# Hybrid pooling and short-convolution gated block with gated FFN

A Trainium2 kernel in Tile, and a series of changes to it. Each change is traced through the code, then its result is given.

The kernel streams weight chunks by DMA into `wraw`, splits each into `hi` and `lo` float32r parts on ScalarE and VectorE, and multiplies with three products per block on TensorE. It forms the pooled branch and the short convolution per 128-channel tile. The convolution output, gate, output and FFN products are then run by `group`, which mixes plain blocks (four "c" banks) with Strassen blocks (four "q" banks called `prods`, drained into four `e` tiles). Activations live in tags "a", "x", "b" and "xp" with 20, 8, 12 and 16 slots, and the rows in `s_rows`, `h_rows` and `a_rows` are turned into matmul operands by TensorE transposes through "q" banks. Tile places all semaphores, so what remains to be got right is the slot counts, the order of first writes within a tag, and the SBUF total.

## The reference

~~~python
import jax, jax.numpy as jnp
from jax import lax
import numpy as np
D_MODEL = 2048
BATCH = 1
SEQ = 256
DEPTH = 1
N_META = 16
POOL_WIDTH = D_MODEL
POOL_WINDOWS = (2, 4, 8, 16)
N_POOL_GROUPS = len(POOL_WINDOWS)
POOL_GROUP = POOL_WIDTH // N_POOL_GROUPS
CONV_WIDTH = D_MODEL
CONV_K = 3
N_BRANCHES = 2
FFN_HIDDEN = ((8 * D_MODEL // 3 + 255) // 256) * 256
IN_PROJ_WIDTH = POOL_WIDTH + 3 * CONV_WIDTH + N_BRANCHES * D_MODEL
EPS = 1e-6
kernel_name = "hybrid_pool_shortconv_gated_block"
def rms_norm(x, g):
    xf = x.astype(jnp.float32)
    y = xf * lax.rsqrt(jnp.mean(xf * xf, axis=-1, keepdims=True) + EPS)
    return (y * g.astype(jnp.float32)).astype(x.dtype)
def causal_multiscale_pool(u):
    b, l, _ = u.shape
    ug = u.reshape(b, l, N_POOL_GROUPS, POOL_GROUP).astype(jnp.float32)
    c = jnp.concatenate([jnp.zeros((b, 1, N_POOL_GROUPS, POOL_GROUP), jnp.float32),
                         jnp.cumsum(ug, axis=1)], axis=1)
    t1 = jnp.arange(1, l + 1, dtype=jnp.float32)
    outs = []
    for gi, w in enumerate(POOL_WINDOWS):
        cg = c[:, :, gi]
        c_lag = jnp.pad(cg, ((0, 0), (w - 1, 0), (0, 0)))[:, :l]
        win_sum = cg[:, 1:] - c_lag
        count = jnp.minimum(t1, jnp.float32(w))[None, :, None]
        outs.append(win_sum / count - ug[:, :, gi])
    return jnp.stack(outs, axis=2).astype(u.dtype)
def causal_depthwise_conv(v, w):
    l = v.shape[1]
    vp = jnp.pad(v, ((0, 0), (CONV_K - 1, 0), (0, 0)))
    return sum(w[k][None, None, :] * vp[:, k:k + l] for k in range(CONV_K))
def setup_inputs(seed: int = 0) -> dict:
    key = jax.random.key(seed)
    ks = jax.random.split(key, 16)
    f32 = jnp.float32
    nrm = lambda k, shape, scale: jax.random.normal(k, shape, f32) * scale
    return {
        "x": nrm(ks[0], (BATCH, SEQ, D_MODEL), 1.0),
        "meta_tokens": nrm(ks[1], (N_META, D_MODEL), 1.0),
        "norm_mix_g": 1.0 + nrm(ks[2], (D_MODEL,), 0.02),
        "w_in": nrm(ks[3], (D_MODEL, IN_PROJ_WIDTH), D_MODEL ** -0.5),
        "b_gate": nrm(ks[4], (N_BRANCHES * D_MODEL,), 0.02),
        "pool_w": nrm(ks[5], (N_POOL_GROUPS, POOL_GROUP, POOL_GROUP), POOL_GROUP ** -0.5),
        "pool_scale": 1.0 + nrm(ks[6], (POOL_WIDTH,), 0.02),
        "conv_w": nrm(ks[7], (CONV_K, CONV_WIDTH), CONV_K ** -0.5),
        "conv_out_w": nrm(ks[8], (CONV_WIDTH, D_MODEL), CONV_WIDTH ** -0.5),
        "w_o": nrm(ks[9], (D_MODEL, D_MODEL), D_MODEL ** -0.5),
        "norm_ffn_g": 1.0 + nrm(ks[10], (D_MODEL,), 0.02),
        "w_gate_up": nrm(ks[11], (D_MODEL, 2 * FFN_HIDDEN), D_MODEL ** -0.5),
        "w_down": nrm(ks[12], (FFN_HIDDEN, D_MODEL), FFN_HIDDEN ** -0.5),
        "norm_final_g": 1.0 + nrm(ks[13], (D_MODEL,), 0.02),
    }
def reference(x, meta_tokens, norm_mix_g, w_in, b_gate, pool_w, pool_scale, conv_w,
              conv_out_w, w_o, norm_ffn_g, w_gate_up, w_down, norm_final_g):
    b = x.shape[0]
    meta = jnp.broadcast_to(meta_tokens[None].astype(x.dtype), (b, N_META, D_MODEL))
    h = jnp.concatenate([meta, x], axis=1)
    splits = np.cumsum([POOL_WIDTH, CONV_WIDTH, CONV_WIDTH, CONV_WIDTH, D_MODEL]).tolist()
    for _ in range(DEPTH):
        hn = rms_norm(h, norm_mix_g)
        proj = hn @ w_in
        u, gb_in, gc_in, v_in, ga_lin, gbr_lin = jnp.split(proj, splits, axis=-1)
        pooled = causal_multiscale_pool(u)
        y_a = jnp.einsum("blgc,gcd->blgd", pooled, pool_w).reshape(b, -1, POOL_WIDTH)
        y_a = y_a * pool_scale
        y_b = (gb_in * causal_depthwise_conv(gc_in * v_in, conv_w)) @ conv_out_w
        gates = jax.nn.sigmoid(jnp.concatenate([ga_lin, gbr_lin], axis=-1) + b_gate)
        g_a, g_b = jnp.split(gates, 2, axis=-1)
        h = h + (g_a * y_a + g_b * y_b) @ w_o
        hn = rms_norm(h, norm_ffn_g)
        gate, up = jnp.split(hn @ w_gate_up, 2, axis=-1)
        h = h + (jax.nn.silu(gate) * up) @ w_down
    out = rms_norm(h, norm_final_g)
    return out[:, N_META:]
_drawn_inputs = setup_inputs
def setup_inputs(seed=0):
    import zlib
    import numpy as np
    out = dict(_drawn_inputs(seed))
    spreads = {}
    factors = {'norm_mix_g': 2.862,
     'b_gate': 8.0,
     'pool_scale': 26.689,
     'norm_ffn_g': 14.405,
     'norm_final_g': 7.683}
    for name, (base, spread) in spreads.items():
        noise = np.random.default_rng([zlib.crc32(name.encode()), seed]).standard_normal(out[name].shape)
        drawn = base * np.exp(spread * noise) if base else spread * noise
        out[name] = __import__('jax').numpy.asarray(drawn.astype(out[name].dtype))
    for name, factor in factors.items():
        out[name] = (out[name] * factor).astype(out[name].dtype)
    return out
~~~

## The kernel

This version passes the check below.

~~~python
from contextlib import ExitStack
import concourse.bass as bass
import concourse.tile as tile
from concourse import mybir
from concourse._compat import with_exitstack
from concourse.masks import make_identity
F32 = mybir.dt.float32
F32R = mybir.dt.float32r
AF = mybir.ActivationFunctionType
ALU = mybir.AluOpType
PSUM = bass.MemoryType.PSUM
P = 128
D = 2048
KT = D // P
NMETA = 16
SEQ = 256
T = NMETA + SEQ
HALO = 2
NH = SEQ + HALO
WINDOWS = (2, 4, 8, 16)
GT = KT // len(WINDOWS)
FF = 5632
FT = FF // P
EPS = 1e-6
CH = 8
HEAD = CH // 2
RAWS = 5
RING = 3
BW = 4
BC = BW * P
NC = D // BC
NB = SEQ // P
FC = FF // BC
C_GMIX, C_CONV, C_GFFN = 0, 16, 64
NCONST = 80
CPAD = 96
SPAD = 60
TPAD = 320
T0 = TPAD - T
@with_exitstack
def block_kernel(ctx: ExitStack, tc: tile.TileContext, xT, xn, gfin, consts, spread, weights, out):
    nc = tc.nc
    one = ctx.enter_context(tc.tile_pool(name="one", bufs=1))
    apool = ctx.enter_context(tc.tile_pool(name="apool", bufs=1))
    wraw = ctx.enter_context(tc.tile_pool(name="wraw", bufs=RAWS))
    whi = ctx.enter_context(tc.tile_pool(name="whi", bufs=RING))
    wlo = ctx.enter_context(tc.tile_pool(name="wlo", bufs=RING))
    ps = ctx.enter_context(tc.tile_pool(name="ps", bufs=4, space=PSUM))
    scope = ExitStack()
    bpool = scope.enter_context(tc.tile_pool(name="bpool", bufs=KT - 2 * MIXED))
    spool = scope.enter_context(tc.tile_pool(name="spool", bufs=KT))
    early = ExitStack()
    tmp = early.enter_context(tc.tile_pool(name="tmp", bufs=1))
    cst = one.tile([P, CPAD], F32, name="cst")
    xall = one.tile([P, KT, T], F32, name="xall", tag="stream")
    ones = one.tile([P, P], F32, name="ones")
    ident = one.tile([P, P], F32, name="ident")
    nc.scalar.dma_start(out=cst[:, :NCONST], in_=consts)
    nc.vector.memset(ones, 1.0)
    def col(base, j):
        return cst[:, base + j : base + j + 1]
    state = {"tile": 0, "loaded": 0, "cut": 0, "ready": 0, "bank": 0}
    def bank(tag=None):
        if tag is None:
            tag = "qc"[state["bank"] % 2]
            state["bank"] += 1
        return ps.tile([P, 512], F32, name="acc", tag=tag, bufs=4)
    def ring(name, n=SEQ):
        return tmp.tile([P, n], F32, name=name, tag="ring", bufs=10)
    def keep(name, slot):
        return tmp.tile([P, NH], F32, name=name, tag=f"keep{slot}")
    dummy = bank()
    for _ in range(WARM):
        nc.tensor.matmul(out=dummy[:, :P], lhsT=ones, rhs=ones, start=True, stop=True)
    make_identity(nc, ident)
    raws = {}
    n_chunks = weights.shape[0]
    def load(c, eng=None, parts=1):
        raw = wraw.tile([P, CH * P], F32, name="raw")
        step = CH * P // parts
        for s in range(0, CH * P, step):
            (eng or nc.sync).dma_start(out=raw[:, s : s + step], in_=weights[c, :, s : s + step])
        raws[c] = raw
    jobs, held_tiles, splits = job_list(n_chunks), [], {}
    homes = [whi], [wlo]
    def part(j):
        used = [sum(1 for _, h in held_tiles if h == i) for i in range(len(homes[0]))]
        i = used.index(min(used))
        assert used[i] < RING
        held_tiles.append((j, i))
        return [home[i].tile([P, CH * P], F32R, name=n) for home, n in zip(homes, ("hi", "lo"))]
    def cut(hi, lo, raw):
        nc.scalar.copy(out=hi, in_=raw)
        nc.vector.tensor_tensor(out=lo, in0=raw, in1=hi, op=ALU.subtract)
    def split_weights(j, parts=1):
        kind, c = jobs[j]
        if kind == 1:
            raw = raws.pop(c)
            hi, lo = part(j)
            step = CH * P // parts
            for s in range(0, CH * P, step):
                q = slice(s, s + step)
                cut(hi[:, q], lo[:, q], raw[:, q])
            splits[j] = hi, lo
        else:
            r0, r1_ = raws.pop(c), raws.pop(c + 1)
            b12, b11, b22, b21 = r0[:, :BC], r0[:, BC:], r1_[:, :BC], r1_[:, BC:]
            ta = sums.tile([P, 2 * BC], F32, name="ta")
            td = sums.tile([P, 2 * BC], F32, name="td")
            (ah, al), (bh, bl), (ch, cl), (dh, dl) = [part(j) for _ in range(4)]
            nc.vector.tensor_tensor(out=ta[:, :BC], in0=b11, in1=b12, op=ALU.add)
            cut(bh[:, :BC], bl[:, :BC], b11)
            nc.vector.tensor_tensor(out=ta[:, BC:], in0=b12, in1=b22, op=ALU.add)
            nc.vector.tensor_tensor(out=td[:, :BC], in0=ta[:, :BC], in1=b22, op=ALU.add)
            nc.vector.tensor_tensor(out=td[:, BC:], in0=td[:, :BC], in1=b21, op=ALU.add)
            cut(ah, al, ta)
            cut(dh, dl, td)
            cut(ch, cl, r1_)
            splits[j] = {"b11": (bh[:, :BC], bl[:, :BC]),
                         "t1": (ah[:, :BC], al[:, :BC]), "t3": (ah[:, BC:], al[:, BC:]),
                         "t2": (dh[:, :BC], dl[:, :BC]), "t4": (dh[:, BC:], dl[:, BC:]),
                         "b22": (ch[:, :BC], cl[:, :BC]), "b21": (ch[:, BC:], cl[:, BC:])}
        state["ready"] = j + 1
        state["cut"] = c + (1 if kind == 1 else 2)
    def advance(j):
        held_tiles[:] = [h for h in held_tiles if h[0] >= j]
        splits.pop(j - 1, None)
        while True:
            while state["loaded"] < min(state["cut"] + RAWS, n_chunks):
                load(state["loaded"])
                state["loaded"] += 1
            r = state["ready"]
            if r == len(jobs) or len(held_tiles) + jobs[r][0] > RING * len(homes[0]):
                return
            split_weights(r)
    def next_tile():
        c, i = divmod(state["tile"], CH)
        if i == 0:
            advance(c)
        state["tile"] += 1
        hi, lo = splits[c]
        return hi[:, i * P : (i + 1) * P], lo[:, i * P : (i + 1) * P]
    def next_block():
        c, i = divmod(state["tile"], CH)
        assert i % BW == 0
        if i == 0:
            advance(c)
        state["tile"] += BW
        hi, lo = splits[c]
        return hi[:, i * P : (i + BW) * P], lo[:, i * P : (i + BW) * P]
    def mm_rows(p, a, b, block, first, last):
        hi, lo = block
        t = slice(a.shape[-1] - SEQ + b * P, a.shape[-1] - SEQ + (b + 1) * P)
        nc.tensor.matmul(out=p, lhsT=a[:, 0, t], rhs=hi, start=first, stop=False)
        nc.tensor.matmul(out=p, lhsT=a[:, 0, t], rhs=lo, start=False, stop=False)
        nc.tensor.matmul(out=p, lhsT=a[:, 1, t], rhs=hi, start=False, stop=last)
    def rows(acts):
        ps_ = [bank() for _ in range(NB)]
        for k, a in enumerate(acts):
            blk = next_block()
            for b in range(NB):
                mm_rows(ps_[b], a, b, blk, k == 0, k == len(acts) - 1)
        return ps_
    def mm_pair(p, a, off, first, last):
        hi, lo = next_tile()
        nc.tensor.matmul(out=p, lhsT=hi, rhs=a[:, :, off : off + SEQ], start=first, stop=False)
        nc.tensor.matmul(out=p[:, :SEQ], lhsT=lo, rhs=a[:, 0, off : off + SEQ], start=False, stop=last)
    def mm_flat(p, a, off, n, first, last):
        hi, lo = next_tile()
        p = p[:, :n]
        nc.tensor.matmul(out=p, lhsT=hi, rhs=a[:, 0, off : off + n], start=first, stop=False)
        nc.tensor.matmul(out=p, lhsT=hi, rhs=a[:, 1, off : off + n], start=False, stop=False)
        nc.tensor.matmul(out=p, lhsT=lo, rhs=a[:, 0, off : off + n], start=False, stop=last)
    def pair(rhs, off=0):
        p = bank()
        for i, a in enumerate(rhs):
            mm_pair(p, a, off, i == 0, i == len(rhs) - 1)
        return p
    def flat(rhs, off, n):
        p = bank()
        for i, a in enumerate(rhs):
            mm_flat(p, a, off, n, i == 0, i == len(rhs) - 1)
        return p
    def join(p):
        b = ring("b")
        nc.scalar.copy(out=b, in_=p[:, SEQ : 2 * SEQ])
        t = ring("t")
        nc.vector.tensor_tensor(out=t, in0=p[:, :SEQ], in1=b, op=ALU.add)
        return t
    def binary(o, a, b, op=ALU.mult):
        nc.vector.tensor_tensor(out=o, in0=a, in1=b, op=op)
        return o
    def split(dst, src, scale=None):
        n = src.shape[-1]
        hi, lo = dst[:, 0, :n], dst[:, 1, :n]
        if scale is None:
            nc.scalar.copy(out=hi, in_=src)
            nc.vector.tensor_tensor(out=lo, in0=src, in1=hi, op=ALU.subtract)
        else:
            nc.scalar.activation(out=hi, in_=src, func=AF.Copy, scale=scale)
            nc.vector.scalar_tensor_tensor(out=lo, in0=src, scalar=scale, in1=hi, op0=ALU.mult, op1=ALU.subtract)
        return dst[:, :, :n]
    def wide(src, scale=None):
        return split(spool.tile([P, 2, TPAD], F32R, name="xp", tag="xp")[:, :, T0:], src, scale)
    slots = {"a": 20, "x": 8}
    def slot(tag, shape, dt=F32):
        if tag == "b":
            return bpool.tile(shape, dt, name="zact", tag="b")
        if tag == "s":
            return spool.tile(shape, dt, name="hp", tag="xp")
        return apool.tile(shape, dt, name="act", tag=tag, bufs=slots[tag])
    def narrow(src, tag):
        return split(slot(tag, [P, 2, SEQ], F32R), src)
    def turn(src, make, tag=None):
        for j in range(0, BW, 2):
            p = bank(tag)
            for i in range(2):
                for b in range(NB):
                    q = i * SEQ + b * P
                    nc.tensor.transpose(out=p[:, q : q + P], in_=src[b][:, (j + i) * P : (j + i + 1) * P], identity=ident)
            make(j // 2, p)
    def forms_of(*t):
        return {f"a{b + 1}{i + 1}": tuple(t[i][:, h, t[i].shape[-1] - SEQ + b * P :][:, :P] for h in range(2))
                for i in range(2) for b in range(NB)}
    def pair_forms(p, tile_of, strassen, g=(None, None), spare="x"):
        if not strassen:
            t = [split(tile_of([P, 2, SEQ]), p[:, i * SEQ : (i + 1) * SEQ], g[i]) for i in range(2)]
            return forms_of(*t)
        f, d = [slot(spare, [P, 4, P]) for _ in range(2)]
        if g[0] is None:
            nc.scalar.copy(out=f, in_=p)
        else:
            for i in range(2):
                nc.scalar.activation(out=f[:, 2 * i : 2 * i + 2, :], in_=p[:, i * SEQ : (i + 1) * SEQ], func=AF.Copy,
                                     scale=g[i])
        binary(d[:, 0], f[:, 1], f[:, 3], ALU.subtract)
        binary(d[:, 2], f[:, 0], f[:, 1], ALU.subtract)
        binary(d[:, 1], d[:, 0], f[:, 0], ALU.subtract)
        binary(d[:, 3], f[:, 2], d[:, 1], ALU.add)
        forms = {}
        for names, src in zip(FORMS, (f, d)):
            hi, lo = tile_of([P, 4, P]), tile_of([P, 4, P])
            cut(hi, lo, src)
            forms.update({n: (hi[:, i, :], lo[:, i, :]) for i, n in enumerate(names)})
        return forms
    def add_square(acc, src, first):
        if first:
            nc.scalar.activation(out=acc, in_=src, func=AF.Square)
            return
        sq = ring("sq", src.shape[-1])
        nc.scalar.activation(out=sq, in_=src, func=AF.Square)
        binary(acc, acc, sq, ALU.add)
    def rsqrt(r, ms, sd, y, y2, m2):
        nc.scalar.activation(out=sd, in_=ms, func=AF.Sqrt)
        nc.vector.reciprocal(out=y, in_=sd)
        nc.vector.tensor_tensor(out=y2, in0=y, in1=y, op=ALU.mult)
        nc.vector.scalar_tensor_tensor(out=m2, in0=ms, scalar=-0.5, in1=y2, op0=ALU.mult, op1=ALU.mult)
        nc.vector.scalar_tensor_tensor(out=r, in0=m2, scalar=1.5, in1=y, op0=ALU.add, op1=ALU.mult)
    def mean(o, p):
        nc.vector.tensor_scalar(out=o, in0=p, scalar1=1.0 / D, scalar2=EPS, op0=ALU.mult, op1=ALU.add)
    def rstd(acc, n, name):
        tot = bank()
        nc.tensor.matmul(out=tot[:, :n], lhsT=ones, rhs=acc, start=True, stop=True)
        ms = ring("ms", n)
        mean(ms, tot[:, :n])
        r = tmp.tile([P, n], F32, name=name)
        rsqrt(r, ms, ring("sd", n), ring("y", n), ring("y2", n), ring("m2", n))
        return r
    def square_sum(n, name):
        return tmp.tile([P, n], F32, name=name, tag="ssq")
    xsp = []
    heads = [bank() for _ in range(HEAD)]
    w0 = WINDOWS[0]
    for c in range(KT * HEAD // CH):
        k0 = c * CH // HEAD
        k1 = k0 + CH // HEAD
        parts = 2 if c == 0 else 1
        if c == 0:
            for k in range(k0, k1):
                nc.sync.dma_start(out=xall[:, k : k + 1, :], in_=xT[:, k : k + 1, :])
        else:
            nc.sync.dma_start(out=xall[:, k0:k1, :], in_=xT[:, k0:k1, :])
        load(c, nc.scalar if c == 0 else None, parts)
        state["loaded"] = c + 1
    for c in range(KT * HEAD // CH):
        k0 = c * CH // HEAD
        k1 = k0 + CH // HEAD
        xsp += [wide(xall[:, k, :], col(C_GMIX, k)) for k in range(k0, k1)]
        held_tiles.clear()
        split_weights(c, 2 if c == 0 else 1)
        for k in range(k0, k1):
            for m in range(HEAD):
                cc, i = divmod(state["tile"], CH)
                state["tile"] += 1
                hi, lo = splits[cc]
                hi, lo = hi[:, i * P : (i + 1) * P], lo[:, i * P : (i + 1) * P]
                p, a, f, last = heads[m][:, : SEQ + w0], xsp[k], NMETA - w0, k == KT - 1
                nc.tensor.matmul(out=p, lhsT=hi, rhs=a[:, 0, f:], start=k == 0, stop=False)
                nc.tensor.matmul(out=p, lhsT=hi, rhs=a[:, 1, f:], start=False, stop=False)
                nc.tensor.matmul(out=p, lhsT=lo, rhs=a[:, 0, f:], start=False, stop=last)
    acc1 = square_sum(T, "acc1")
    for k in range(KT):
        add_square(acc1, xall[:, k, :], k == 0)
    pooled = []
    def pool(j, p, r):
        w = WINDOWS[j // GT]
        n = SEQ + w
        u = binary(ring("u", n), p[:, :n], r[:, T - n :])
        s, lo, d = u, 0, 1
        while d < w:
            nxt = ring("win", n)
            nc.vector.tensor_tensor(out=nxt[:, lo + d :], in0=s[:, lo + d :], in1=s[:, lo : n - d], op=ALU.add)
            s, lo, d = nxt, lo + d, 2 * d
        pl = ring("pl")
        nc.vector.scalar_tensor_tensor(out=pl, in0=s[:, w:], scalar=1.0 / w, in1=u[:, w:],
                                       op0=ALU.mult, op1=ALU.subtract)
        pooled.append(narrow(pl, "a"))
    w = WINDOWS[HEAD // GT]
    p = flat(xsp, NMETA - w, SEQ + w)
    r1 = rstd(acc1, T, "r1")
    for j in range(HEAD):
        pool(j, heads[j], r1)
    pool(HEAD, p, r1)
    for j in range(HEAD + 1, KT):
        w = WINDOWS[j // GT]
        pool(j, flat(xsp, NMETA - w, SEQ + w), r1)
    yp = {}
    for c in range(NC):
        sp = slot("b", [P, BC])
        nc.gpsimd.dma_start(out=sp, in_=spread[:, 2, c * BC : (c + 1) * BC])
        for b, p in enumerate(rows(pooled[c * GT : (c + 1) * GT])):
            yp[b, c] = binary(slot("a", [P, BC]), p, sp)
    rh, rs = r1[:, T - NH :], r1[:, NMETA:]
    xf, zf = [], []
    def unite_x(m):
        xm = slot("x", [P, BC])
        for i in range(2):
            nc.scalar.copy(out=xm[:, i * SEQ : (i + 1) * SEQ], in_=xall[:, 2 * m + i, NMETA:])
        xf.append(pair_forms(xm, lambda shape: slot("ax"[m % 2], shape, F32R), True))
    for j in range(KT):
        gc = binary(keep("gc", 0), flat(xsp, NMETA - HALO, NH)[:, :NH], rh)
        v = binary(ring("v", NH), flat(xsp, NMETA - HALO, NH)[:, :NH], rh)
        q = binary(ring("q", NH), gc, v)
        y = ring("c0")
        nc.scalar.activation(out=y, in_=q[:, :SEQ], func=AF.Copy, scale=col(C_CONV, j))
        for i in (1, 2):
            o = ring("c1") if i == 1 else keep("cv", 1)[:, :SEQ]
            nc.vector.scalar_tensor_tensor(out=o, in0=q[:, i : i + SEQ], scalar=col(C_CONV + i * KT, j), in1=y,
                                           op0=ALU.mult, op1=ALU.add)
            y = o
        g = binary(ring("g"), join(pair(xsp, NMETA)), rs)
        x = xall[:, j, NMETA:]
        nc.vector.scalar_tensor_tensor(out=x, in0=x, scalar=col(C_GMIX, j), in1=rs, op0=ALU.mult, op1=ALU.mult)
        if j >= KT // 2 and j % 4 == 0 and len(xf) < MIXED:
            unite_x(len(xf))
        if j % 2 == 0:
            zm = slot("x", [P, BC])
        binary(zm[:, j % 2 * SEQ : (j % 2 + 1) * SEQ], g, y)
        if j % 2:
            united = j // 2 < MIXED
            zf.append(pair_forms(zm, lambda shape: slot("a" if united else "b", shape, F32R), united))
    early.close()
    xf += [forms_of(*[wide(xall[:, k, :]) for k in (2 * m, 2 * m + 1)]) for m in range(MIXED, KT // 2)]
    for homes_, n in zip(homes, ("whi2", "wlo2")):
        homes_.append(scope.enter_context(tc.tile_pool(name=n, bufs=RING)))
    sums = scope.enter_context(tc.tile_pool(name="sums", bufs=1))
    tmr = scope.enter_context(tc.tile_pool(name="tmr", bufs=1))
    sf, s_rows = {}, {}
    def turn_s(c, tag=None):
        def make(m, p):
            m += 2 * c
            sf[m] = pair_forms(p, lambda shape: slot("a", shape, F32R), m // 2 == NC // 2)
        turn(s_rows.pop(c), make, tag)
    state["job"] = state["tile"] // CH
    plans = iter([plan for *_, plan in groups()])
    def take():
        j = state["job"]
        advance(j)
        state["job"] += 1
        return splits[j]
    def mm3(p, a, w, first, last):
        (ah, al), (wh, wl) = a, w
        nc.tensor.matmul(out=p, lhsT=ah, rhs=wh, start=first, stop=False)
        nc.tensor.matmul(out=p, lhsT=ah, rhs=wl, start=False, stop=False)
        nc.tensor.matmul(out=p, lhsT=al, rhs=wh, start=False, stop=last)
    def group(forms, late, held=0, home="x"):
        plan = next(plans)
        plain = {k: bank("c") for k in ("11", "12", "21", "22")}
        prods = {k: bank("q") for k in ("p1", "p5", "p6", "p7")}
        banks = {**plain, **prods}
        count = {k: 0 for k in banks}
        n_s = sum(s for _, s in plan)
        total = {k: n_s for k in prods}
        total.update({k: 2 * (len(plan) - n_s) + (n_s if k != "22" else -2 * held) for k in plain})
        def add(key, a, w):
            count[key] += 1
            mm3(banks[key], a, w, count[key] == 1, count[key] == total[key])
        def plain_step(f, k, w, keys):
            for key in keys:
                b, c = int(key[0]), int(key[1]) - 1
                add(key, f[f"a{b}{k + 1}"], [x[:, c * BC : (c + 1) * BC] for x in w])
        extra, kept = None, []
        for i, (m, s) in enumerate(plan):
            if m in late:
                late.pop(m)()
            if s:
                w = take()
                for key, a, b in UNIT:
                    add(key, forms[m][a], w[b])
            else:
                for k in range(2):
                    w = take()
                    if i < len(plan) - held:
                        plain_step(forms[m], k, w, ("11", "12", "21", "22"))
                    else:
                        kept.append((forms[m], k, w))
            if s and all(not x for _, x in plan[i + 1 :]):
                e = {k: slot(home, [P, BC]) for k in plain}
                nc.scalar.copy(out=e["11"], in_=prods["p1"])
                binary(e["12"], prods["p6"], e["11"], ALU.add)
                binary(e["21"], prods["p7"], e["12"], ALU.add)
                binary(e["12"], prods["p5"], e["12"], ALU.subtract)
                binary(e["22"], prods["p5"], e["21"], ALU.subtract)
                extra = e
        return plain, extra, kept, plain_step
    ys = one.tile([P, NB, D], F32, name="ys", tag="stream")
    def places(plain, g):
        for key in plain:
            b, cb = int(key[0]) - 1, 2 * g + int(key[1]) - 1
            yield key, b, cb, slice(cb * BC, (cb + 1) * BC)
    for g in range(NC // 2):
        plain, e, _, _ = group(zf, {})
        for key, b, cb, q in places(plain, g):
            binary(ys[:, b, q], plain[key], e[key], ALU.add)
    for g in range(NC // 2):
        late = {6: lambda: [turn_s(c, "q") for c in range(NC // 2)]} if g else {}
        gates = []
        for i in range(2):
            bias = []
            for cb in (2 * g, 2 * g + 1):
                bias.append(slot("b", [P, BC]))
                nc.gpsimd.dma_start(out=bias[-1], in_=spread[:, i, cb * BC : (cb + 1) * BC])
            plain, e, _, _ = group(xf, late, home="b")
            for key, b, cb, q in places(plain, g):
                binary(e[key], plain[key], e[key], ALU.add)
                binary(e[key], e[key], bias[cb - 2 * g], ALU.add)
                nc.scalar.activation(out=e[key], in_=e[key], func=AF.Sigmoid)
            for key, b, cb, q in places(plain, g):
                binary(e[key], e[key], ys[:, b, q] if i else yp[b, cb])
            gates.append(e)
        for key, b, cb, q in places(plain, g):
            s_rows.setdefault(cb, []).append(binary(gates[1][key], gates[1][key], gates[0][key], ALU.add))
    hn = one.tile([P, NB, D], F32, name="hn", tag="stream")
    nc.gpsimd.dma_start(out=hn, in_=xn)
    sq2 = one.tile([P, NB, NC], F32, name="sq2")
    st2 = one.tile([P, NB, SPAD], F32, name="st2")
    hf, h_rows = {}, {}
    def h_rows_of(c):
        h_rows[c] = []
        for b in range(NB):
            r = slot("x", [P, BC])
            nc.scalar.activation(out=r, in_=hn[:, b, c * BC : (c + 1) * BC], func=AF.Copy, scale=st2[:, b, 1:2])
            h_rows[c].append(r)
    def turn_h(c, tag=None):
        def make(m, p):
            m += 2 * c
            hf[m] = pair_forms(p, lambda shape: slot("b" if m < 2 else "s", shape, F32R), m < STRASSEN,
                               [col(C_GFFN, 2 * m + i) for i in range(2)], "s")
        turn(h_rows.pop(c), make, tag)
    for g in range(NC // 2):
        if g == 0:
            late = {NC: lambda: [turn_s(c, "q") for c in range(NC // 2, NC)]}
        else:
            late = {KT // 2 - 2: lambda: [(h_rows_of(i), turn_h(i, "q")) for i in range(2)]}
        plain, e, _, _ = group(sf, late)
        for key in plain:
            b, cb = int(key[0]) - 1, 2 * g + int(key[1]) - 1
            h = hn[:, b, cb * BC : (cb + 1) * BC]
            binary(h, h, e[key], ALU.add)
        for key in plain:
            b, cb = int(key[0]) - 1, 2 * g + int(key[1]) - 1
            h = hn[:, b, cb * BC : (cb + 1) * BC]
            binary(h, plain[key], h, ALU.add)
            junk = tmr.tile([P, BC], F32, name="junk", tag="row", bufs=2)
            nc.scalar.activation(out=junk, in_=h, func=AF.Square, accum_out=sq2[:, b, cb : cb + 1])
        if g == 0:
            for b in range(NB):
                ms, s, sd = [st2[:, b, i : i + 1] for i in range(3)]
                binary(ms, sq2[:, b, 0:1], sq2[:, b, 1:2], ALU.add)
                mean(sd, ms)
                nc.scalar.activation(out=sd, in_=sd, func=AF.Sqrt)
                nc.vector.reciprocal(out=s, in_=sd)
    h_rows_of(2)
    h_rows_of(NC - 1)
    for b in range(NB):
        ms, s, sd, rest, r, y, y2, m2, sq = [st2[:, b, i : i + 1] for i in range(9)]
        binary(ms, ms, sq2[:, b, 2:3], ALU.add)
        binary(ms, ms, sq2[:, b, 3:4], ALU.add)
        mean(ms, ms)
        rsqrt(r, ms, sq, y, y2, m2)
        binary(rest, s, sd)
        nc.vector.tensor_scalar(out=rest, in0=rest, scalar1=-1.0, scalar2=2.0, op0=ALU.mult, op1=ALU.add)
        binary(rest, rest, sd)
        binary(rest, rest, r)
    a_rows = {}
    def turn_a(c, af, m0):
        def make(m, p):
            af[m0 + m] = pair_forms(p, lambda shape: slot(next(order), shape, F32R), m0 + m < 2, spare="s")
        order = af["order"]
        turn(a_rows.pop(c), make, "q")
    def gate_up(c, late):
        plain, e, _, _ = group(hf, late)
        rest = [st2[:, b, 3:4] for b in range(NB)]
        out_ = []
        for b in range(NB):
            g, u = e[f"{b + 1}1"], e[f"{b + 1}2"]
            binary(g, plain[f"{b + 1}1"], g, ALU.add)
            sg = tmr.tile([P, BC], F32, name="sg", tag="row", bufs=2)
            nc.scalar.activation(out=sg, in_=g, func=AF.Sigmoid, scale=rest[b])
            binary(u, plain[f"{b + 1}2"], u, ALU.add)
            nc.vector.scalar_tensor_tensor(out=g, in0=g, scalar=rest[b], in1=sg, op0=ALU.mult, op1=ALU.mult)
            nc.vector.scalar_tensor_tensor(out=g, in0=u, scalar=rest[b], in1=g, op0=ALU.mult, op1=ALU.mult)
            out_.append(g)
        a_rows[c] = out_
    c = 0
    tail = {}
    for ci, n in enumerate(CHUNKS):
        af = {"order": iter(["a"] * slots["a"])}
        for i in range(n):
            late = {}
            if c == 0:
                late[KT // 2 - 4] = lambda: turn_h(NC - 2, "q")
                late[KT // 2 - 2] = lambda: turn_h(NC - 1, "q")
            elif i > 0:
                late[KT // 2 - 3] = lambda c=c, i=i: turn_a(c - 1, af, 2 * (i - 1))
            gate_up(c, late)
            c += 1
        last = ci == len(CHUNKS) - 1
        if last:
            gf, hg, junk = {}, {}, slot("b", [P, BC])
            for c_ in range(NC):
                gf[c_] = slot("s", [P, BC])
                nc.gpsimd.dma_start(out=gf[c_], in_=gfin[:, c_ * BC : (c_ + 1) * BC])
                for b in range(NB):
                    hg[b, c_] = slot("b", [P, BC])
            fin = tmr
            sq = fin.tile([P, NB, NC + 1], F32, name="sq")
            st = fin.tile([P, NB, 7], F32, name="st")
            preload = fin.tile([P, 1], F32, name="preload")
        def square(b, i, q):
            nc.scalar.activation(out=junk[:, : q.stop - q.start], in_=hn[:, b, q], func=AF.Square,
                                 accum_out=sq[:, b, i : i + 1])
            if i == 0:
                nc.scalar.activation(out=preload, in_=ones[:, 0:1], func=AF.Sqrt)
        def weigh(b, q):
            c_ = q.start // BC
            r = slice(q.start - c_ * BC, q.stop - c_ * BC)
            nc.vector.tensor_tensor(out=hg[b, c_][:, r], in0=hn[:, b, q], in1=gf[c_][:, r], op=ALU.mult)
        def gather(b, i):
            base, ms, part_ = st[:, b, 0:1], st[:, b, 1:2], sq[:, b, i : i + 1]
            if i == 1:
                binary(base, sq[:, b, 0:1], part_, ALU.add)
                mean(base, base)
            elif i > 1:
                nc.vector.scalar_tensor_tensor(out=base if i < NC else ms, in0=part_, scalar=1.0 / D, in1=base,
                                               op0=ALU.mult, op1=ALU.add)
        def finish(b, between=lambda: None):
            ms, sd, y, y2, m2, r = [st[:, b, i : i + 1] for i in range(1, 7)]
            between()
            rsqrt(r, ms, sd, y, y2, m2)
            for n_ in (0, 2, 1, 3):
                o = hg[b, n_]
                if n_ == 2:
                    nc.scalar.activation(out=o, in_=o, func=AF.Copy, scale=r)
                else:
                    nc.vector.tensor_scalar(out=o, in0=o, scalar1=r, scalar2=None, op0=ALU.mult)
                (nc.sync if n_ < 2 else nc.scalar).dma_start(
                    out=out[b * P : (b + 1) * P, n_ * BC : (n_ + 1) * BC], in_=o)
        for g in range(NC // 2):
            late = {2 * n - 2: lambda: turn_a(c - 1, af, 2 * (n - 1))} if g == 0 else {}
            ends = last and g == NC // 2 - 1
            plain, e, kept, step = group(af, late, HELD if ends else 0)
            keys = [f"{b + 1}{i + 1}" for b in range(NB) for i in range(2)]
            for key in keys:
                b, cb = int(key[0]) - 1, 2 * g + int(key[1]) - 1
                h = hn[:, b, cb * BC : (cb + 1) * BC]
                binary(h, h, e[key], ALU.add)
            for key in keys:
                b, cb = int(key[0]) - 1, 2 * g + int(key[1]) - 1
                h = hn[:, b, cb * BC : (cb + 1) * BC]
                if ends and key == "22":
                    binary(h, plain[key], h, ALU.add)
                    lots = [slice(i * BC // 2, (i + 1) * BC // 2) for i in range(2)]
                    where = [slice(cb * BC + q.start, cb * BC + q.stop) for q in lots]
                    for i, q in enumerate(lots):
                        p = bank("q")[:, : BC // 2]
                        for n_, (f, k, w) in enumerate(kept):
                            mm3(p, f[f"a2{k + 1}"], [x[:, BC + q.start : BC + q.stop] for x in w], n_ == 0,
                                n_ == len(kept) - 1)
                        binary(h[:, q], p, h[:, q], ALU.add)
                        square(b, cb + i, where[i])
                    weigh(b, where[0])
                    gather(b, cb)
                    gather(b, cb + 1)
                    finish(b, lambda: weigh(b, where[1]))
                    continue
                for f, k, w in kept:
                    step(f, k, w, (key,))
                binary(h, plain[key], h, ALU.add)
                if last:
                    i, q = NC if cb == NC - 1 else cb, slice(cb * BC, (cb + 1) * BC)
                    square(b, i, q)
                    weigh(b, q)
                    gather(b, i)
                    if i == NC:
                        finish(b)
    scope.close()
HELD = 3
STRASSEN = 3
MIXED = 2
CHUNKS = (4, 4, 3)
FORMS = ("a11", "a21", "a12", "a22"), ("s1", "s2", "s3", "s4")
UNIT = (("p1", "a11", "b11"), ("p5", "s1", "t1"), ("p6", "s2", "t2"), ("p7", "s3", "t3"),
        ("11", "a12", "b21"), ("12", "s4", "b22"), ("21", "a22", "t4"))
WARM = 12
def tiles_of(w):
    import numpy as np
    k, m = w.shape
    return np.asarray(w).reshape(k // P, P, m // P, P).transpose(2, 0, 1, 3)
def plan_of(n, at, first=0):
    marked = range(first, first + len(at))
    plain = iter([m for m in range(n) if m not in marked])
    marked = iter(marked)
    return [(next(marked), True) if i in at else (next(plain), False) for i in range(n)]
def groups():
    for what in ("conv", "gates"):
        for g in range(NC // 2):
            for w in (what,) if what == "conv" else ("gate 0", "gate 1"):
                yield w, 0, g, plan_of(KT // 2, (2, 5))
    for g in range(NC // 2):
        yield "out", 0, g, plan_of(KT // 2, ((4, 7), (0, 3))[g], NC)
    c = 0
    for n in CHUNKS:
        for i in range(n):
            at = (0, 3) if c + i == 0 else (1, 4) if (n - i) % 2 else (0, 3, 6)
            yield "up", c + i, 0, plan_of(KT // 2, at)
        for g in range(NC // 2):
            yield "down", c, g, plan_of(2 * n, (0,) if c + n == FC and g == 1 else (0, 3))
        c += n
def job_list(n_chunks):
    tail = [s for *_, plan in groups() for _, s in plan]
    c = n_chunks - 2 * len(tail)
    jobs = [(1, i) for i in range(c)]
    for s in tail:
        jobs += [(4, c)] if s else [(1, c), (1, c + 1)]
        c += 2
    return jobs
def by_rows(t):
    m, k = t.shape[:2]
    return t.reshape(m // BW, BW, k, P, P).transpose(0, 2, 1, 3, 4)
def stream_of(w_in, pool_w, conv_out_w, w_o, w_gate_up, w_down):
    import numpy as np
    wi = tiles_of(w_in)
    wp = np.concatenate([tiles_of(g) for g in np.asarray(pool_w)])
    wc, wo, wg, wd = (tiles_of(w) for w in (conv_out_w, w_o, w_gate_up, w_down))
    rows = [wi[:HEAD].transpose(1, 0, 2, 3)] + [wi[j] for j in range(HEAD, KT)]
    rows += [by_rows(wp[c * BW : (c + 1) * BW]) for c in range(NC)]
    for j in range(KT):
        rows += [wi[2 * KT + j], wi[3 * KT + j], wi[KT + j]]
    of = {"conv": wc, "gate 0": wi[4 * KT : 5 * KT], "gate 1": wi[5 * KT :], "out": wo, "up": wg, "down": wd}
    for what, c, g, plan in groups():
        if what == "up":
            w, k0, c1, c2 = wg, 0, c * BW, FT + c * BW
        else:
            w, k0, c1, c2 = of[what], c * BW, 2 * g * BW, (2 * g + 1) * BW
        for m, s in plan:
            for k in (k0 + 2 * m, k0 + 2 * m + 1):
                blocks = [w[c1 : c1 + BW, k], w[c2 : c2 + BW, k]]
                rows += blocks[::-1] if s else blocks
    total = sum(r.size for r in rows) // (P * P)
    out = np.empty((total // CH, P, CH, P), wi.dtype)
    flat, i = out.transpose(0, 2, 1, 3), 0
    for r in rows:
        for t in r.reshape(-1, P, P):
            flat[i // CH, i % CH] = t
            i += 1
    return out.reshape(total // CH, P, CH * P)
def kernel(x, meta_tokens, norm_mix_g, w_in, b_gate, pool_w, pool_scale, conv_w, conv_out_w, w_o,
           norm_ffn_g, w_gate_up, w_down, norm_final_g):
    import numpy as np
    import concourse.bacc as bacc
    from concourse.bass_utils import run_bass_kernel_spmd
    def cols(v):
        return np.asarray(v).reshape(-1, P).T
    seq = np.concatenate([np.asarray(meta_tokens), np.asarray(x)[0]], axis=0)
    arrays = {
        "xT": np.ascontiguousarray(seq.reshape(T, KT, P).transpose(2, 1, 0)),
        "xn": np.ascontiguousarray(np.asarray(x)[0].reshape(NB, P, D).transpose(1, 0, 2)),
        "gfin": np.ascontiguousarray(np.broadcast_to(np.asarray(norm_final_g), (P, D))),
        "consts": np.ascontiguousarray(np.concatenate(
            [cols(v) for v in (norm_mix_g, conv_w, norm_ffn_g)], axis=1)),
        "spread": np.ascontiguousarray(np.broadcast_to(
            np.concatenate([np.asarray(b_gate), np.asarray(pool_scale)]).reshape(1, 3, D), (P, 3, D))),
        "weights": stream_of(w_in, pool_w, conv_out_w, w_o, w_gate_up, w_down),
    }
    nc = bacc.Bacc("TRN2", target_bir_lowering=False, num_devices=1,
                   dynamic_dma_scratch_size=2048)
    args = [nc.dram_tensor(n, v.shape, mybir.dt.from_np(v.dtype), kind="ExternalInput").ap()
            for n, v in arrays.items()]
    args.append(nc.dram_tensor("out", (SEQ, D), F32, kind="ExternalOutput").ap())
    with tile.TileContext(nc) as tc:
        block_kernel(tc, *args)
    r = run_bass_kernel_spmd(nc, [arrays], core_ids=[0])
    return r.results[0]["out"].reshape(1, SEQ, D)
~~~

## The check

Each version is built for the chip and then run in the instruction-level simulator with its race detector on. The run must end, and the outputs must be finite and agree with the reference within bounds. A version can fail by a data race (a PSUM bank conflict among them), a semaphore race, a deadlock, NaN or inf, wrong values, a read of memory that it has not written, or a refusal by the build. The simulator fills memory that was never written with NaN and refuses most reads of bytes that still belong to an earlier tile. Tile gives a tile its slot at its first write; tiles of one tag take their slots in the order in which the code first writes them, while other ready work may be reordered; a deadlock over slots is found when the kernel is built.

## Change 1, to the kernel above

~~~diff
--- before.py
+++ after.py
@@ -324,23 +324,29 @@
     for j in range(HEAD + 1, KT):
         w = WINDOWS[j // GT]
         pool(j, flat(xsp, NMETA - w, SEQ + w), r1)
+    for k in range(KT):
+        x = xall[:, k, :]
+        nc.vector.scalar_tensor_tensor(out=x, in0=x, scalar=col(C_GMIX, k), in1=r1, op0=ALU.mult, op1=ALU.mult)
+    xsp = [wide(xall[:, k, :]) for k in range(KT)]
     yp = {}
     for c in range(NC):
         sp = slot("b", [P, BC])
         nc.gpsimd.dma_start(out=sp, in_=spread[:, 2, c * BC : (c + 1) * BC])
         for b, p in enumerate(rows(pooled[c * GT : (c + 1) * GT])):
             yp[b, c] = binary(slot("a", [P, BC]), p, sp)
-    rh, rs = r1[:, T - NH :], r1[:, NMETA:]
     xf, zf = [], []
-    def unite_x(m):
-        xm = slot("x", [P, BC])
-        for i in range(2):
-            nc.scalar.copy(out=xm[:, i * SEQ : (i + 1) * SEQ], in_=xall[:, 2 * m + i, NMETA:])
-        xf.append(pair_forms(xm, lambda shape: slot("ax"[m % 2], shape, F32R), True))
+    for m in range(KT // 2):
+        if m < MIXED:
+            xm = slot("x", [P, BC])
+            for i in range(2):
+                nc.scalar.copy(out=xm[:, i * SEQ : (i + 1) * SEQ], in_=xall[:, 2 * m + i, NMETA:])
+            xf.append(pair_forms(xm, lambda shape: slot("ax"[m % 2], shape, F32R), True))
+        else:
+            xf.append(forms_of(*xsp[2 * m : 2 * m + 2]))
     for j in range(KT):
-        gc = binary(keep("gc", 0), flat(xsp, NMETA - HALO, NH)[:, :NH], rh)
-        v = binary(ring("v", NH), flat(xsp, NMETA - HALO, NH)[:, :NH], rh)
-        q = binary(ring("q", NH), gc, v)
+        gc = keep("gc", 0)
+        nc.scalar.copy(out=gc, in_=flat(xsp, NMETA - HALO, NH)[:, :NH])
+        q = binary(ring("q", NH), flat(xsp, NMETA - HALO, NH)[:, :NH], gc)
         y = ring("c0")
         nc.scalar.activation(out=y, in_=q[:, :SEQ], func=AF.Copy, scale=col(C_CONV, j))
         for i in (1, 2):
@@ -348,11 +354,7 @@
             nc.vector.scalar_tensor_tensor(out=o, in0=q[:, i : i + SEQ], scalar=col(C_CONV + i * KT, j), in1=y,
                                            op0=ALU.mult, op1=ALU.add)
             y = o
-        g = binary(ring("g"), join(pair(xsp, NMETA)), rs)
-        x = xall[:, j, NMETA:]
-        nc.vector.scalar_tensor_tensor(out=x, in0=x, scalar=col(C_GMIX, j), in1=rs, op0=ALU.mult, op1=ALU.mult)
-        if j >= KT // 2 and j % 4 == 0 and len(xf) < MIXED:
-            unite_x(len(xf))
+        g = join(pair(xsp, NMETA))
         if j % 2 == 0:
             zm = slot("x", [P, BC])
         binary(zm[:, j % 2 * SEQ : (j % 2 + 1) * SEQ], g, y)
@@ -360,7 +362,6 @@
             united = j // 2 < MIXED
             zf.append(pair_forms(zm, lambda shape: slot("a" if united else "b", shape, F32R), united))
     early.close()
-    xf += [forms_of(*[wide(xall[:, k, :]) for k in (2 * m, 2 * m + 1)]) for m in range(MIXED, KT // 2)]
     for homes_, n in zip(homes, ("whi2", "wlo2")):
         homes_.append(scope.enter_context(tc.tile_pool(name=n, bufs=RING)))
     sums = scope.enter_context(tc.tile_pool(name="sums", bufs=1))
~~~

The change rescales `xall` in place by `r1` and the mix gain after pooling, rebuilds `xsp` from it, and feeds the convolution and gates from the rescaled values. Two things are to be checked: whether every matmul on the old `xsp` tiles precedes the writes that reuse their sixteen `spool` slots, and whether tags "a" and "x" can hold `xf`'s earlier united forms beside `yp` and `zf`.

The old tiles fill the sixteen "xp" slots of `spool`. Their readers are the `heads` matmuls and the `flat(xsp, ...)` calls, the last one inside `pool(j, flat(xsp, NMETA - w, SEQ + w), r1)` at `j` = 15. Only below that loop is `xsp` rebound; `rows` reads `pooled` alone. No old reader waits for a new tile, so all sixteen slots come free. `xall` is scaled over all `T` columns, halo included, so `gc`, the second product and `g` need no further `r1`.

On "a", each `rows` call frees four `pooled` tiles and `yp` takes two. Then `yp` holds 8, `xf[0]` 4, and `zf[0]` and `zf[1]` 4 each: 20 of 20.

On "x", two sets of `xm`, `f`, `d` and four `xf[1]` tiles make ten writes. The last two take slots given up by the scratch of `m` = 0, whose results go to "a". Afterwards `xf[1]` keeps 4 of 8; `zm`, `f` and `d` need 3, and the `e` tiles of `group(zf, {})` fit the remaining 4.

Verdict: it passes the check.

Result: the version passed the check.

## Change 2, on top of change 1

~~~diff
--- before.py
+++ after.py
@@ -222,11 +222,11 @@
     def forms_of(*t):
         return {f"a{b + 1}{i + 1}": tuple(t[i][:, h, t[i].shape[-1] - SEQ + b * P :][:, :P] for h in range(2))
                 for i in range(2) for b in range(NB)}
-    def pair_forms(p, tile_of, strassen, g=(None, None), spare="x"):
+    def pair_forms(p, tile_of, strassen, g=(None, None)):
         if not strassen:
             t = [split(tile_of([P, 2, SEQ]), p[:, i * SEQ : (i + 1) * SEQ], g[i]) for i in range(2)]
             return forms_of(*t)
-        f, d = [slot(spare, [P, 4, P]) for _ in range(2)]
+        f, d = [slot("x", [P, 4, P]) for _ in range(2)]
         if g[0] is None:
             nc.scalar.copy(out=f, in_=p)
         else:
@@ -370,7 +370,7 @@
     def turn_s(c, tag=None):
         def make(m, p):
             m += 2 * c
-            sf[m] = pair_forms(p, lambda shape: slot("a", shape, F32R), m // 2 == NC // 2)
+            sf[m] = pair_forms(p, lambda shape: slot("a", shape, F32R), m < 2)
         turn(s_rows.pop(c), make, tag)
     state["job"] = state["tile"] // CH
     plans = iter([plan for *_, plan in groups()])
@@ -466,11 +466,11 @@
         def make(m, p):
             m += 2 * c
             hf[m] = pair_forms(p, lambda shape: slot("b" if m < 2 else "s", shape, F32R), m < STRASSEN,
-                               [col(C_GFFN, 2 * m + i) for i in range(2)], "s")
+                               [col(C_GFFN, 2 * m + i) for i in range(2)])
         turn(h_rows.pop(c), make, tag)
     for g in range(NC // 2):
         if g == 0:
-            late = {NC: lambda: [turn_s(c, "q") for c in range(NC // 2, NC)]}
+            late = {3: lambda: [turn_s(c, "q") for c in range(NC // 2, NC)]}
         else:
             late = {KT // 2 - 2: lambda: [(h_rows_of(i), turn_h(i, "q")) for i in range(2)]}
         plain, e, _, _ = group(sf, late)
@@ -506,7 +506,7 @@
     a_rows = {}
     def turn_a(c, af, m0):
         def make(m, p):
-            af[m0 + m] = pair_forms(p, lambda shape: slot(next(order), shape, F32R), m0 + m < 2, spare="s")
+            af[m0 + m] = pair_forms(p, lambda shape: slot(next(order), shape, F32R), m0 + m < 2)
         order = af["order"]
         turn(a_rows.pop(c), make, "q")
     def gate_up(c, late):
@@ -628,10 +628,8 @@
     import numpy as np
     k, m = w.shape
     return np.asarray(w).reshape(k // P, P, m // P, P).transpose(2, 0, 1, 3)
-def plan_of(n, at, first=0):
-    marked = range(first, first + len(at))
-    plain = iter([m for m in range(n) if m not in marked])
-    marked = iter(marked)
+def plan_of(n, at):
+    marked, plain = iter(range(len(at))), iter(range(len(at), n))
     return [(next(marked), True) if i in at else (next(plain), False) for i in range(n)]
 def groups():
     for what in ("conv", "gates"):
@@ -639,7 +637,7 @@
             for w in (what,) if what == "conv" else ("gate 0", "gate 1"):
                 yield w, 0, g, plan_of(KT // 2, (2, 5))
     for g in range(NC // 2):
-        yield "out", 0, g, plan_of(KT // 2, ((4, 7), (0, 3))[g], NC)
+        yield "out", 0, g, plan_of(KT // 2, ((2, 5), (0, 3))[g])
     c = 0
     for n in CHUNKS:
         for i in range(n):
~~~

The change moves the output projection's Strassen forms to `sf[0]` and `sf[1]`, advances a `turn_s` call, and takes all `pair_forms` scratch from tag "x". Two things are to be checked: whether `turn_a`'s `f` and `d` can be written before `group`'s `e` tiles when `prods` hold the "q" banks, and whether tag "a" can hold `sf[0]` to `sf[3]` beside live `xf` and `yp` tiles.

In the third chunk `n` is 3, so at `i` = 1 the plan is `(0, 3, 6)` and the block order is 0, 3, 4, 1, 5, 6, 2, 7. Blocks 0, 1 and 2 accumulate into `prods`, which hold all four "q" banks from the first block until `e` reads them after block 2. The call `late[KT // 2 - 3]` fires at block 5, two blocks earlier, and `turn_a` with `m0` = 0 asks for a fifth "q" bank.

Both forms there are Strassen forms, so `f` and `d` are now tiles of "x", the tag of `e`. The code writes `f` before `e`, and tiles of one tag are first written in code order. So `e` waits for `f`, `f` for the transposes, the transposes for a "q" bank, and the bank for `e`. Six free "x" slots do not help. The four "c" banks also wait for `e`, and the next group finds none.

Tag "a" holds four `yp` and four `xf[0]` tiles; `sf[0]` to `sf[3]` need 4 + 4 + 2 + 2 = 12 of the 12 left. The circle through "q" and "x" stops the build.

Verdict: it deadlocks.

Result: the version deadlocked.

~~~text
DeadlockException: Deadlock detected!
Tile acc_12522 (needed by I-12523, InstMatmult from kernel.py::220) is waiting for a slot of tag 'q' of pool 'ps' (bufs=4); all of that tag's slots are held by acc_12372, acc_12373, acc_12374, acc_12375.
Tile hi_12784 (needed by I-12786, InstTensorCopy from kernel.py::93) is waiting for a slot of tag 'hi' (without tag= or offset=, a tile's tag is its name) of pool 'whi' (bufs=3); all of that tag's slots are held by hi_12690, hi_12748, hi_12752.
Tile acc_12738 (needed by I-12772, InstMatmult from kernel.py::384) is waiting for a slot of tag 'c' of pool 'ps' (bufs=4); all of that tag's slots are held by acc_12368, acc_12369, acc_12370, acc_12371.
[cut]
~~~

## Change 3, on top of change 1

~~~diff
--- before.py
+++ after.py
@@ -466,11 +466,11 @@
         def make(m, p):
             m += 2 * c
             hf[m] = pair_forms(p, lambda shape: slot("b" if m < 2 else "s", shape, F32R), m < STRASSEN,
-                               [col(C_GFFN, 2 * m + i) for i in range(2)], "s")
+                               [col(C_GFFN, 2 * m + i) for i in range(2)])
         turn(h_rows.pop(c), make, tag)
     for g in range(NC // 2):
         if g == 0:
-            late = {NC: lambda: [turn_s(c, "q") for c in range(NC // 2, NC)]}
+            late = {3: lambda: [turn_s(c, "q") for c in range(NC // 2, NC)]}
         else:
             late = {KT // 2 - 2: lambda: [(h_rows_of(i), turn_h(i, "q")) for i in range(2)]}
         plain, e, _, _ = group(sf, late)
~~~

The change takes the scratch tiles of `turn_h`'s Strassen forms from tag "x" instead of "s", and triggers the second `turn_s` pair at block 3 of the output projection. Two things are to be checked: whether eight "x" slots suffice for `group`'s four `e` tiles, the `h_rows` tiles, `f` and `d` together, and whether `turn_s` obtains its "q" banks before `prods` are first written.

In the output projection's second pass the block order is 4, 0, 1, 5, 2, 3, 6, 7, with 4 and 5 marked. The four `e` tiles are written after block 5, which empties `prods`; the `KT // 2 - 2` call comes at block 6. On "x" the write order is thus `e` (4), two `h_rows` tiles, then `f` and `d`: 8 of 8. Later `f` and `d` tiles and the second pair of rows take slots freed by the transposes, by `cut`, and by `binary(h, h, e[key], ALU.add)`, none of which waits for a later "x" tile. `hf[0]` and `hf[1]` go to 8 of 12 "b" slots.

In the first pass the order is 0, 1, 2, 3, 4, 6, 7, 5. Block 3 stands just before block 4, the first to write `prods`. The two `turn_s` calls use four "q" banks, drained into 12 "a" tiles beside the 8 of `sf[0]` to `sf[3]`: 20 of 20. Their `f` and `d` precede `e`, which is written after block 5, and depend on no `prods` bank of this pass.

Verdict: it passes the check.

Result: the version passed the check.

## Change 4, on top of change 1

~~~diff
--- before.py
+++ after.py
@@ -434,7 +434,7 @@
         for key, b, cb, q in places(plain, g):
             binary(ys[:, b, q], plain[key], e[key], ALU.add)
     for g in range(NC // 2):
-        late = {6: lambda: [turn_s(c, "q") for c in range(NC // 2)]} if g else {}
+        late = {2: lambda: [turn_s(c, "q") for c in range(NC // 2)]} if g else {}
         gates = []
         for i in range(2):
             bias = []
~~~

The change triggers the first two `turn_s` calls at block 2 of the second gate pass instead of block 6. Two things are to be checked: whether the "q" banks used by `turn_s` can be drained before `prods` need them, and whether tag "a" can hold `sf[0]` to `sf[3]` while `xf[0]` and the remaining `yp` tiles are still to be read.

`plan_of(KT // 2, (2, 5))` gives the block order 2, 3, 0, 4, 5, 1, 6, 7, so `late` key 2 fires at the very first block, and only in the `i` = 0 group because `late.pop(m)` removes it. `prods` are created at the top of `group` but take slots at their first write, at block 0, the third block. The two `turn_s` calls open four "q" banks ahead of them; the former `prods` were already drained into the earlier group's `e`. The rows in `s_rows` come from the first pass, complete in the code above. Each bank is emptied by `split` into "a" tiles, so the "q" slots return before `prods` need them.

Of the 20 "a" slots, `zf[0]` and `zf[1]` left 8 free after the convolution groups, and the first gate pass read four of the eight `yp` tiles. Still held are four `yp` tiles and the four of `xf[0]`, so 12 are free. `sf[0]` to `sf[3]` are not Strassen forms here (`m // 2 == NC // 2` holds for 4 and 5), and take two tiles each: 8 of 12.

Verdict: it passes the check.

Result: the version passed the check.

## Change 5, on top of change 1

~~~diff
--- before.py
+++ after.py
@@ -34,7 +34,7 @@
 C_GMIX, C_CONV, C_GFFN = 0, 16, 64
 NCONST = 80
 CPAD = 96
-SPAD = 60
+SPAD = 38
 TPAD = 320
 T0 = TPAD - T
 @with_exitstack
@@ -47,7 +47,7 @@
     wlo = ctx.enter_context(tc.tile_pool(name="wlo", bufs=RING))
     ps = ctx.enter_context(tc.tile_pool(name="ps", bufs=4, space=PSUM))
     scope = ExitStack()
-    bpool = scope.enter_context(tc.tile_pool(name="bpool", bufs=KT - 2 * MIXED))
+    bpool = scope.enter_context(tc.tile_pool(name="bpool", bufs=KT))
     spool = scope.enter_context(tc.tile_pool(name="spool", bufs=KT))
     early = ExitStack()
     tmp = early.enter_context(tc.tile_pool(name="tmp", bufs=1))
~~~

The change raises `bpool` from twelve buffers to sixteen and narrows `st2` from 60 columns to 38. Two things are to be checked: whether the enlarged `bpool` fits in each partition's SBUF together with `whi2`, `wlo2`, `sums`, `tmr` and the other open pools, and whether every column of `st2` that the code indexes lies below the new `SPAD`.

Bytes per partition when `sums` opens, with `tmp` already closed by `early.close()`: `one` holds 384 for `cst`, 17,408 for tag "stream", 1,024 for `ones` and `ident`, 32 for `sq2` and 320 for `st2` (304, padded to a multiple of 32), together 19,168. `apool` has 28 tiles of 2,048, or 57,344. `wraw` takes 20,480, `whi` and `wlo` 24,576, `bpool` now 16 × 2,048 = 32,768, `spool` 16 × 2,560 = 40,960, and `whi2` with `wlo2` another 24,576. The sum is 219,872.

The Trainium skill's page "SBUF — State Buffer" gives 224 KiB, 229,376 bytes, less the DMA scratch, which `dynamic_dma_scratch_size=2048` sets here. That leaves at most 7,456 bytes. `ta` and `td` in `sums` need 2 × 4,096 = 8,192, and `tmr` would want more than 4,096 after that.

`st2` is indexed up to column 8, by `for i in range(9)`, so 38 columns suffice. The narrowing saves 480 − 320 = 160 bytes against the 8,192 that four more `bpool` tiles cost, so `sums` cannot be placed.

Verdict: the build refuses it.

Result: the version was refused by the build.

~~~text
ValueError: Not enough space for pool "sums" with 8 kb per partition, max_allocated=0 in MemoryType.SB. There was 7.125 kb per partition left
  Pool allocated at kernel.py:367
  line 713, in kernel: block_kernel(tc, *args)
~~~

## Change 6, to the kernel above

~~~diff
--- before.py
+++ after.py
@@ -34,7 +34,7 @@
 C_GMIX, C_CONV, C_GFFN = 0, 16, 64
 NCONST = 80
 CPAD = 96
-SPAD = 60
+SPAD = 38
 TPAD = 320
 T0 = TPAD - T
 @with_exitstack
@@ -47,7 +47,7 @@
     wlo = ctx.enter_context(tc.tile_pool(name="wlo", bufs=RING))
     ps = ctx.enter_context(tc.tile_pool(name="ps", bufs=4, space=PSUM))
     scope = ExitStack()
-    bpool = scope.enter_context(tc.tile_pool(name="bpool", bufs=KT - 2 * MIXED))
+    bpool = scope.enter_context(tc.tile_pool(name="bpool", bufs=KT))
     spool = scope.enter_context(tc.tile_pool(name="spool", bufs=KT))
     early = ExitStack()
     tmp = early.enter_context(tc.tile_pool(name="tmp", bufs=1))
~~~

The change gives `bpool` `KT` buffers instead of `KT - 2 * MIXED` and reduces `SPAD` from 60 to 38. Two things are to be checked: whether the per-partition SBUF total stays within capacity once `whi2`, `wlo2`, `sums` and `tmr` are open beside the larger `bpool`, and whether all slices taken from `st2` stay inside its reduced width.

Four more `bpool` tiles of `BC` float32 values cost 4 × 2,048 = 8,192 bytes per partition, while `SPAD` = 38 gives back 480 − 320 = 160, the 304 bytes of `st2` being padded to 320. The pools open beside `sums` are then `one` 19,168, `apool` (20 + 8) × 2,048 = 57,344, `wraw` 5 × 4,096 = 20,480, `whi`, `wlo`, `whi2` and `wlo2` 12,288 each or 49,152, `bpool` 32,768 and `spool` 40,960. `tmp` no longer counts, since `early.close()` precedes them. Together they make 219,872 bytes.

A partition has 224 KiB, 229,376 bytes, by the Trainium skill's page "SBUF — State Buffer", and the DMA scratch of `dynamic_dma_scratch_size=2048` comes off it: 227,328. What remains is 7,456 at most. `sums` holds `ta` and `td`, each `2 * BC` float32 values, so 8,192 bytes are asked for, before `tmr` is even opened.

The slices of `st2` run from column 0 to column 8: `range(3)`, `1:2`, `3:4` and `range(9)`. All lie below 38, so the narrowing itself is harmless; the total is what does not fit.

Verdict: the build refuses it.

Result: the version was refused by the build.

~~~text
ValueError: Not enough space for pool "sums" with 8 kb per partition, max_allocated=0 in MemoryType.SB. There was 7.125 kb per partition left
  Pool allocated at kernel.py:366
  line 712, in kernel: block_kernel(tc, *args)
~~~
